# A change to a kernel

A Trainium2 kernel in raw Bass. Each change is traced through the code before it is run; then its result is given, and at the end why.

## The inputs

From the reference program:

~~~python
D_MODEL = 1024
BATCH = 1
SEQ = 512
DEPTH = 2
HEAD_DIM = 128
RET_HEADS = 4
MOBA_HEADS = 4
FOX_HEADS = 8
RET_WIDTH = RET_HEADS * HEAD_DIM
MOBA_WIDTH = MOBA_HEADS * HEAD_DIM
FOX_WIDTH = FOX_HEADS * HEAD_DIM
RET_CHUNK = 128
MOBA_BLOCK = 256
MOBA_TOPK = 3
MOBA_Q_CHUNK = 32
FOX_Q_BLOCK = 128
N_REL_BUCKETS = 32
REL_MAX_DISTANCE = 128
ROPE_BASE = 10000.0
RMS_EPS = 1e-6
GN_EPS = 1e-5
NEG = -1e30
FFN_HIDDEN = ((8 * D_MODEL + 3 * 256 - 1) // (3 * 256)) * 256
N_EVEN = (DEPTH + 1) // 2
N_ODD = DEPTH // 2
EVEN_IN = 4 * RET_WIDTH + 3 * MOBA_WIDTH
ODD_IN = 3 * FOX_WIDTH + FOX_HEADS
kernel_name = "hybrid_retention_moba_fox_block"
_drawn_inputs = setup_inputs
def setup_inputs(seed: int = 0) -> dict:
    key = jax.random.key(seed)
    ks = jax.random.split(key, 15)
    f32 = jnp.float32
    def w(k, shape, fan_in):
        return jax.random.normal(k, shape, f32) * (fan_in ** -0.5)
    def gain(k, shape):
        return 1.0 + 0.05 * jax.random.normal(k, shape, f32)
    return {
        "x": jax.random.normal(ks[0], (BATCH, SEQ, D_MODEL), f32),
        "rel_bias": 0.5 * jax.random.normal(ks[1], (N_REL_BUCKETS, MOBA_HEADS), f32),
        "norm_mix_pre": gain(ks[2], (DEPTH, D_MODEL)),
        "norm_mix_post": gain(ks[3], (DEPTH, D_MODEL)),
        "norm_ffn_pre": gain(ks[4], (DEPTH, D_MODEL)),
        "norm_ffn_post": gain(ks[5], (DEPTH, D_MODEL)),
        "even_w_in": w(ks[6], (N_EVEN, D_MODEL, EVEN_IN), D_MODEL),
        "even_gn": gain(ks[7], (N_EVEN, RET_WIDTH)),
        "even_w_out": w(ks[8], (N_EVEN, RET_WIDTH + MOBA_WIDTH, D_MODEL), RET_WIDTH + MOBA_WIDTH),
        "odd_w_in": w(ks[9], (N_ODD, D_MODEL, ODD_IN), D_MODEL),
        "odd_b_forget": 2.0 + 0.5 * jax.random.normal(ks[10], (N_ODD, FOX_HEADS), f32),
        "odd_w_out": w(ks[11], (N_ODD, FOX_WIDTH, D_MODEL), FOX_WIDTH),
        "ffn_w_in": w(ks[12], (DEPTH, D_MODEL, 2 * FFN_HIDDEN), D_MODEL),
        "ffn_w_out": w(ks[13], (DEPTH, FFN_HIDDEN, D_MODEL), FFN_HIDDEN),
    }
def setup_inputs(seed=0):
    import zlib
    import numpy as np
    out = dict(_drawn_inputs(seed))
    spreads = {}
    factors = {}
    for name, (base, spread) in spreads.items():
        noise = np.random.default_rng([zlib.crc32(name.encode()), seed]).standard_normal(out[name].shape)
        drawn = base * np.exp(spread * noise) if base else spread * noise
        out[name] = __import__('jax').numpy.asarray(drawn.astype(out[name].dtype))
    for name, factor in factors.items():
        out[name] = (out[name] * factor).astype(out[name].dtype)
    return out
~~~

## The kernel

This version passes the check below. Parts that the changes do not touch are left out, as marked.

~~~python
from contextlib import ExitStack
import numpy as np
import concourse.bass as bass
from concourse import mybir
F32 = mybir.dt.float32
F32R = mybir.dt.float32r
BF16 = mybir.dt.bfloat16
ALU = mybir.AluOpType
ACT = mybir.ActivationFunctionType
AX_X = mybir.AxisListType.X
P = 128
SEQ, DIM, HEAD = 512, 1024, 128
TILES = SEQ // P
KT = DIM // P
RET, MOBA, FOX = 4, 4, 8
HIDDEN = 2816
FT = HIDDEN // P
BUCKETS = 32
MOBA_BLOCK, MOBA_TOPK = 256, 3
assert SEQ // MOBA_BLOCK <= MOBA_TOPK
NEG = -1e30
RMS_EPS, GN_EPS = 1e-6, 1e-5
SCALE = HEAD ** -0.5
DIFFS = SEQ + P
QUERY_ORDER = (3, 0, 2, 1)
RING = 8
AHEAD = 4
CHUNK = 1024
# ... lines 29 to 35 left out
QK1 = FOUT0 + FT
GATE1 = QK1 + 2 * FOX
V1 = GATE1 + 1
OUT1 = V1 + 8
FIN1 = OUT1 + 8
FOUT1 = FIN1 + 2 * FT
N_CHUNKS = FOUT1 + FT
AFTER = [QK0, FIN0, QK1, FIN1, N_CHUNKS]
def build(nc, x_in, weights, norms, gn_gain, rel_bias, forget_bias, ident_in, mask_in, decay_in,
          rotary_in, onehot_in, select_in, out):
    x_tiles = x_in.rearrange("(t p) d -> t p d", p=P)
    out_tiles = out.rearrange("(t p) d -> t p d", p=P)
    bias_rows = nc.dram_tensor("bias_rows", [MOBA, P, DIFFS], F32, kind="Internal")
    with ExitStack() as ctx:
        def sb(name, shape, dt=F32):
            return ctx.enter_context(nc.sbuf_tensor(name, shape, dt))
        def sem(name):
            return ctx.enter_context(nc.semaphore(name))
        arena_at = (nc.sbuf_base + 31) // 32 * 32 + 32
        sb("arena", [P, 90 * 256 + 8])
        def arena(name, shape, kib, dt=F32):
            return nc.alloc_sbuf_tensor_at(name, shape, dt, offset=arena_at + kib * 1024)
        ret_qk = arena("ret_qk", [P, 2 * RET, SEQ], 0)
# ... lines 59 to 62 left out
        decay = arena("decay", [P, RET, SEQ], 56)
        rel = arena("rel", [P, MOBA, SEQ], 64)
        gn = arena("gn", [P, RET * HEAD], 72)
        probs_t = arena("probs_t", [P, 2, TILES, SEQ], 74)
        rotary = arena("rotary", [P, 2, SEQ], 74)
        turned = arena("turned", [P, SEQ], 78)
        onehot = arena("onehot", [P, DIFFS], 80)
        bias_row = arena("bias_row", [P, DIFFS], 83)
        rel_table = arena("rel_table", [P, MOBA], 86)
        fox_qk = arena("fox_qk", [P, 2 * FOX, SEQ], 0)
        fox_v = arena("fox_v", [P, TILES, FOX * HEAD], 32)
        minus_f = arena("minus_f", [P, FOX, SEQ], 48)
        select = arena("select", [P, FOX * P], 64)
        select_r = arena("select_r", [P, FOX * P], 68, F32R)
        f_hi = arena("f_hi", [P, SEQ], 72, F32R)
        f_lo = arena("f_lo", [P, SEQ], 74, F32R)
        gate_work = arena("gate_work", [P, 5, SEQ], 78)
        prod_hi = arena("prod_hi", [P, FT, SEQ], 0, F32R)
        prod_lo = arena("prod_lo", [P, FT, SEQ], 44, F32R)
        x = sb("x", [P, TILES, DIM])
        h_hi = sb("h_hi", [P, KT, SEQ], F32R)
        h_lo = sb("h_lo", [P, KT, SEQ], F32R)
        raw_at = (nc.sbuf_base + 31) // 32 * 32
        w_raw = sb("w_raw", [P, RING, CHUNK])
        w_lo = nc.alloc_sbuf_tensor_at("w_lo", [P, RING, CHUNK], F32R, offset=raw_at)
# ... lines 88 to 94 left out
        ident = sb("ident", [P, P])
# ... lines 96 to 101 left out
        minus_max, row_sum, row_rec = (sb(n, [P, units]) for n in ("minus_max", "row_sum", "row_rec"))
        forget_b = sb("forget_b", [P, 1])
        ps = ctx.enter_context(nc.psum_tensor("ps", [P, 8, SEQ], F32))
        raw_landed = [sem(f"raw_landed{i}") for i in range(RING)]
        hi_done, lo_done, chunk_used = sem("hi_done"), sem("lo_done"), sem("chunk_used")
        x_landed = [sem(f"x_landed{t}") for t in range(TILES)]
        ident_landed, tables_landed = sem("ident_landed"), sem("tables_landed")
        rel_in_landed, rotary_landed = sem("rel_in_landed"), sem("rotary_landed")
        gain_pre_landed, gain_post_landed = sem("gain_pre_landed"), sem("gain_post_landed")
        select_landed, select_ready = sem("select_landed"), sem("select_ready")
        y_done, post_summed, post_rstd, x_updated = (
            sem(n) for n in ("y_done", "post_summed", "post_rstd", "x_updated"))
        pre_summed, pre_rstd, normed, h_turned, h_hi_done, h_ready = (
            sem(n) for n in ("pre_summed", "pre_rstd", "normed", "h_turned", "h_hi_done", "h_ready"))
        evacuated, turned_parts = sem("evacuated"), sem("turned_parts")
        gate_done, gate_scaled = sem("gate_done"), sem("gate_scaled")
        moba_v_done, moba_v_read = sem("moba_v_done"), sem("moba_v_read")
        v_done, fox_v_read = sem("v_done"), sem("fox_v_read")
        rel_rows_done, rel_copied, rel_stored, rel_landed = (
            sem(n) for n in ("rel_rows_done", "rel_copied", "rel_stored", "rel_landed"))
        forget_logit, forget_log, f_ready, f_spread = (
            sem(n) for n in ("forget_logit", "forget_log", "f_ready", "f_spread"))
        ret_scored, ret_decayed, ret_out, ret_centred, ret_summed, ret_rstd, ret_normed, ret_y = (
            sem(n) for n in ("ret_scored", "ret_decayed", "ret_out", "ret_centred", "ret_summed",
                             "ret_rstd", "ret_normed", "ret_y"))
        scored, logits, exped, probs, probs_turned, probs_t_ready = (
            sem(n) for n in ("scored", "logits", "exped", "probs", "probs_turned", "probs_t_ready"))
        head_done, head_hi, head_ready = sem("head_done"), sem("head_hi"), sem("head_ready")
        silu_done, product_done, product_hi, product_ready = (
            sem(n) for n in ("silu_done", "product_done", "product_hi", "product_ready"))
        vec_step, act_step, pool_step = sem("vec_step"), sem("act_step"), sem("pool_step")
        last_summed = sem("last_summed")
        stored = sem("stored")
        block = ctx.enter_context(nc.Block())
        def cols(t, n=1):
            return slice(t * P, (t + n) * P)
        @block.sync
        def _(sp):
            sp.dma_start(x[:, 0], x_tiles[0]).then_inc(x_landed[0], 16)
            sp.dma_start(x[:, 1], x_tiles[1]).then_inc(x_landed[1], 16)
            sp.dma_start(onehot[0:BUCKETS + 1, :], onehot_in).then_inc(rel_in_landed, 16)
            sp.dma_start(rel_table[0:BUCKETS + 1, :], rel_bias).then_inc(rel_in_landed, 16)
            sp.dma_start(w_raw[:, 0], weights[0]).then_inc(raw_landed[0], 16)
# ... lines 145 to 148 left out
            sp.dma_start(w_raw[:, 3], weights[3]).then_inc(raw_landed[3], 16)
            sp.dma_start(rotary[:], rotary_in).then_inc(rotary_landed, 16)
            for i in range(AHEAD, RING):
                sp.dma_start(w_raw[:, i], weights[i]).then_inc(raw_landed[i], 16)
# ... lines 153 to 166 left out
        def _(pool):
            steps = [0]
            def low(c, group=0):
                pool.wait_ge(hi_done, group * RING + (c + 1))
                nc.gpsimd.tensor_tensor(w_lo[:, c % RING], w_raw[:, c % RING],
                                        w_hi[:, c % RING].bitcast(F32), ALU.subtract).then_inc(lo_done, 1)
            def lows(c0, c1):
                n = (c1 - c0) // RING
# ... lines 175 to 179 left out
                for c in range(c0, c1):
                    low(c)
            def own(ins):
                steps[0] += 1
                ins.then_inc(pool_step, 1)
                pool.wait_ge(pool_step, steps[0])
            def rstd(to, of, size, eps, done):
                own(nc.gpsimd.tensor_scalar(of, of, 1.0 / size, eps, ALU.mult, ALU.add))
                nc.gpsimd.tensor_tensor(to, of, minus_half[:, 0:of.shape[1]], ALU.pow).then_inc(done, 1)
            def post_rstds(b, t):
                q = 4 * (b - 1) + t
                if b:
                    pool.wait_ge(post_summed, q + 1)
                    rstd(rstd_post[:, q:q + 1], sum_post[:, q:q + 1], DIM, RMS_EPS, post_rstd)
            def pre_rstds(b, t):
                q = 4 * b + t
                if b < 4:
                    pool.wait_ge(pre_summed, q + 1)
                    rstd(rstd_pre[:, q:q + 1], sum_pre[:, q:q + 1], DIM, RMS_EPS, pre_rstd)
            def boundary(b):
                for t in range(2):
                    post_rstds(b, t)
                    pre_rstds(b, t)
                post_rstds(b, 2)
                if b == 0:
                    low(0)
                    low(1)
                pre_rstds(b, 2)
                post_rstds(b, 3)
                if b == 0:
                    low(2)
                pre_rstds(b, 3)
                if b == 0:
                    low(3)
# ... lines 214 to 248 left out
        def _(act):
            steps = [0]
            def own(ins):
                steps[0] += 1
                ins.then_inc(act_step, 1)
                act.wait_ge(act_step, steps[0])
            def high(c, group=0):
                act.wait_ge(raw_landed[c % RING], group * 16 + 16 * (c // RING + 1))
                nc.scalar.activation(w_hi[:, c % RING], w_raw[:, c % RING], ACT.Copy).then_inc(hi_done, 1)
            def highs(c0, c1):
                n = (c1 - c0) // RING
                if n > 1:
                    with nc.scalar.Fori(0, n) as g:
                        for i in range(RING):
                            high(c0 + i, g)
                    c0 += n * RING
                for c in range(c0, c1):
                    high(c)
# ... lines 267 to 291 left out
            def turned_high(b, t):
                act.wait_ge(h_turned, 4 * b + t + 1)
                nc.scalar.activation(h_hi[:, :, cols(t)],
                                     ps[:, 2 * t:2 * t + 2, :].rearrange("p a (k s) -> p (a k) s", s=P),
                                     ACT.Copy).then_inc(h_hi_done, 1)
            def boundary(b):
                def sums(t, post, pre):
                    if post and b:
                        sum_post_squares(b, t)
                    if pre and b < 4:
                        sum_pre_squares(b, t)
                sums(0, True, True)
                sums(1, True, True)
                sums(2, True, False)
                if b == 0:
                    high(0)
                if b < 4:
                    turned_high(b, 0)
                    turned_high(b, 1)
                if b == 0:
                    high(1)
                    high(2)
                sums(2, False, True)
                if b == 0:
                    high(3)
                sums(3, True, True)
                if b < 4:
                    turned_high(b, 2)
                    turned_high(b, 3)
                if 0 < b < 3:
                    act.wait_ge(normed, 4 * b + 4)
                    act.dma_start(gain_pre[:], norms[b + 1, 0].partition_broadcast(P)).then_inc(gain_pre_landed, 16)
                if 0 < b < 4:
                    act.wait_ge(x_updated, 4 * b)
                    act.dma_start(gain_post[:], norms[b, 1].partition_broadcast(P)).then_inc(gain_post_landed, 16)
            def head_high(hd):
                act.wait_ge(head_done, hd + 1)
                nc.scalar.activation(h_hi[:, hd % KT, :], ps[:, 5 + 2 * (hd % 2), :], ACT.Copy).then_inc(head_hi, 1)
            def attention(heads, unit0, head0, also={}):
                n_units = TILES * heads
                for n in range(n_units + 7):
                    if n < n_units:
                        u, i = unit0 + n, QUERY_ORDER[n % TILES]
                        act.wait_ge(logits, u + 1)
                        nc.scalar.activation(work[:, n % 4, 0:(i + 1) * P], work[:, n % 4, 0:(i + 1) * P],
                                             ACT.Exp, bias=minus_max[:, u:u + 1], scale=-1.0,
                                             accum_out=row_sum[:, u:u + 1]).then_inc(exped, 1)
                    m = n - 3
                    if 0 <= m < n_units:
                        h, i, u = m // TILES, QUERY_ORDER[m % TILES], unit0 + m
                        act.wait_ge(probs_turned, u + 1)
                        if h >= 2:
                            act.wait_ge(head_done, head0 + h - 1)
                        elif unit0 == 0:
                            act.wait_ge(ret_out, RET - 1 + h)
                        nc.scalar.activation(probs_t[:, h % 2, 0:i + 1, cols(i)],
                                             ps[:, 4 + 2 * (u % 2), 0:(i + 1) * P].rearrange("p (j q) -> p j q", q=P),
                                             ACT.Copy).then_inc(probs_t_ready, 1)
                    m = n - 6
                    if m >= 0 and m % TILES == 3:
                        head_high(head0 + m // TILES)
                    if n in also:
                        also[n]()
            def ffn(c0, tile0):
                def pair(p, gate_bank, group=0, step=0):
                    at = group * step
                    c = c0 + 2 * p
                    high(c + AHEAD + 2, group)
                    high(c + AHEAD + 3, group)
                    act.wait_ge(chunk_used, group * RING + (c + 2))
                    if tile0 + p >= 2:
                        act.wait_ge(product_done, at + (tile0 + p - 1))
                    nc.scalar.activation(work[:, p % 2, :], ps[:, gate_bank, :], ACT.Silu).then_inc(silu_done, 1)
                    act.wait_ge(product_done, at + (tile0 + p + 1))
                    nc.scalar.activation(prod_hi[:, at + p, :] if step else prod_hi[:, p, :],
                                         work[:, 2 + p % 2, :], ACT.Copy).then_inc(product_hi, 1)
                high(c0 + AHEAD)
                high(c0 + AHEAD + 1)
                pair(0, 0)
                pair(1, 2)
                with nc.scalar.Fori(0, (FT - 2) // 4) as g:
                    for p in range(2, 6):
                        pair(p, 1 + 4 * (p % 2), g, 4)
            act.dma_start(ident[:], ident_in).then_inc(ident_landed, 16)
            act.dma_start(gain_pre[:], norms[0, 0].partition_broadcast(P)).then_inc(gain_pre_landed, 16)
            boundary(0)
            act.dma_start(decay[:], decay_in).then_inc(tables_landed, 16)
            act.dma_start(gn[:], gn_gain.partition_broadcast(P)).then_inc(tables_landed, 16)
            act.dma_start(masks[:], mask_in).then_inc(tables_landed, 16)
            act.dma_start(forget_b[0:FOX, :], forget_bias).then_inc(tables_landed, 16)
            highs(QK0 + AHEAD, QK0 + 12)
            act.wait_ge(rel_copied, 1)
            act.dma_start(bias_rows.ap(), bias_row[0:MOBA, :].unsqueeze(1).to_broadcast([MOBA, P, DIFFS])).then_inc(rel_stored, 16)
            highs(QK0 + 12, RV0 + 4)
            act.wait_ge(rel_stored, 16)
# ... lines 387 to 391 left out
            def squares_of(h):
                act.wait_ge(ret_centred, h + 1)
                for t in range(TILES):
                    n = TILES * h + t
                    if n:
                        act.wait_ge(ret_summed, n)
                    nc.scalar.activation(squares[:, 0:P], ret_y_rows[:, h, cols(t)], ACT.Square,
                                         accum_out=gn_sum[:, n:n + 1]).then_inc(ret_summed, 1)
            def copy_moba_v(t):
                if t < TILES - 1:
                    act.wait_ge(moba_v_done, t + 1)
                else:
                    act.wait_ge(chunk_used, OUT0)
                nc.scalar.activation(moba_v[:, t, :], ps[:, 5 + 2 * (t % 2), :], ACT.Copy).then_inc(moba_v_read, 1)
# ... lines 406 to 410 left out
            def last_squares():
                squares_of(3)
                copy_moba_v(3)
            def load_gains():
                act.wait_ge(head_done, RET)
                act.dma_start(gain_post[:], norms[0, 1].partition_broadcast(P)).then_inc(gain_post_landed, 16)
                act.dma_start(gain_pre[:], norms[1, 0].partition_broadcast(P)).then_inc(gain_pre_landed, 16)
            attention(MOBA, 0, RET, {
                1: lambda: copy_moba_v(2), 2: last_squares, 4: lambda: head_high(0),
                5: lambda: head_high(1), 7: lambda: head_high(2), 8: lambda: head_high(3),
                9: lambda: high(OUT0 + 3), 14: load_gains})
            highs(OUT0 + 4, FIN0 + AHEAD)
            boundary(1)
            ffn(FIN0, 0)
            highs(FOUT0 + AHEAD + 2, QK1 + AHEAD)
            boundary(2)
            act.dma_start(select[0:FOX, :], select_in).then_inc(select_landed, 16)
            highs(QK1 + AHEAD, GATE1 + 7)
            act.wait_ge(forget_logit, 1)
            own(nc.scalar.activation(gate_work[0:FOX, 3, :], gate_work[0:FOX, 2, :], ACT.Exp))
            nc.scalar.activation(gate_work[0:FOX, 2, :], gate_work[0:FOX, 3, :], ACT.Ln, bias=1.0).then_inc(forget_log, 1)
            highs(GATE1 + 7, OUT1 + 6)
            def copy_v(*tiles):
                for t in tiles:
                    if t < TILES - 1:
                        act.wait_ge(v_done, t + 1)
                    else:
                        act.wait_ge(chunk_used, OUT1)
                    nc.scalar.activation(fox_v[:, t, SEQ:2 * SEQ], ps[:, 4 + t, :], ACT.Copy).then_inc(fox_v_read, 1)
            attention(FOX, TILES * MOBA, KT, {2: lambda: copy_v(0, 2), 3: lambda: copy_v(1, 3)})
            highs(OUT1 + 6, FIN1 + AHEAD)
# ... lines 442 to 459 left out
        def _(vec):
            steps = [0]
            def own(ins):
                steps[0] += 1
                ins.then_inc(vec_step, 1)
                vec.wait_ge(vec_step, steps[0])
            def post(b, t):
# ... lines 467 to 474 left out
                own(nc.vector.scalar_tensor_tensor(
                    out=row, in0=ps[:, 2 * t:2 * t + 2, :].rearrange("p a s -> p (a s)"),
                    scalar=rstd_post[:, q:q + 1], in1=gain_post[:], op0=ALU.mult, op1=ALU.mult))
                nc.vector.tensor_tensor(x[:, t], x[:, t], row, ALU.add).then_inc(x_updated, 1)
            def pre(b, t):
                q = 4 * b + t
# ... lines 481 to 487 left out
                nc.vector.scalar_tensor_tensor(
                    out=row, in0=x[:, t], scalar=rstd_pre[:, q:q + 1], in1=gain_pre[:],
                    op0=ALU.mult, op1=ALU.mult).then_inc(normed, 1)
            def turned_low(b, t):
                vec.wait_ge(h_hi_done, 4 * b + t + 1)
                nc.vector.tensor_tensor(
                    h_lo[:, :, cols(t)], ps[:, 2 * t:2 * t + 2, :].rearrange("p a (k s) -> p (a k) s", s=P),
                    h_hi[:, :, cols(t)].bitcast(F32), ALU.subtract).then_inc(h_ready, 1)
            def boundary(b):
                if b in (2, 4):
                    vec.wait_ge(product_ready, FT * b // 2)
                if b:
                    post(b, 0)
                if b < 4:
                    pre(b, 0)
                if b:
                    post(b, 1)
                if b < 4:
                    pre(b, 1)
                    turned_low(b, 0)
                if b:
                    post(b, 2)
                if b < 4:
                    turned_low(b, 1)
                if b == 0:
                    vec.wait_ge(rel_rows_done, 2)
                    nc.vector.tensor_copy(bias_row[0:MOBA, :].rearrange("h (a s) -> h a s", a=2),
                                          ps[0:MOBA, 6:8, 0:DIFFS // 2]).then_inc(rel_copied, 1)
                if b < 4:
                    pre(b, 2)
                if b:
                    post(b, 3)
                if b < 4:
                    pre(b, 3)
                    turned_low(b, 2)
                    turned_low(b, 3)
            def evacuate(to, bank, scale=None):
                if scale is None:
                    ins = nc.vector.tensor_copy(to, ps[:, bank, :])
                else:
                    ins = nc.vector.tensor_scalar(to, ps[:, bank, :], scale, None, ALU.mult)
                ins.then_inc(evacuated, 1)
            def head_low(hd):
                vec.wait_ge(head_hi, hd + 1)
                nc.vector.tensor_tensor(h_lo[:, hd % KT, :], ps[:, 5 + 2 * (hd % 2), :],
                                        h_hi[:, hd % KT, :].bitcast(F32), ALU.subtract).then_inc(head_ready, 1)
            def attention(heads, unit0, head0, table, also={}):
                n_units = TILES * heads
                for n in range(n_units + 8):
                    if n < n_units:
                        u, h, i = unit0 + n, n // TILES, QUERY_ORDER[n % TILES]
                        vec.wait_ge(scored, u + 1)
                        if n >= 4:
                            vec.wait_ge(probs_turned, u - 3)
                        nc.vector.tensor_tensor_reduce(
                            work[:, n % 4, 0:(i + 1) * P], ps[:, u % 4, 0:(i + 1) * P], table(h, i),
                            -1.0, float(np.finfo(np.float32).max), ALU.add, ALU.min,
                            minus_max[:, u:u + 1]).then_inc(logits, 1)
                    m = n - 1
                    if 0 <= m < n_units:
                        u, i = unit0 + m, QUERY_ORDER[m % TILES]
                        vec.wait_ge(exped, u + 1)
                        own(nc.vector.reciprocal(row_rec[:, u:u + 1], row_sum[:, u:u + 1]))
                        nc.vector.tensor_scalar(work[:, m % 4, 0:(i + 1) * P], work[:, m % 4, 0:(i + 1) * P],
                                                row_rec[:, u:u + 1], None, ALU.mult).then_inc(probs, 1)
                    m = n - 7
                    if m >= 0 and m % TILES == 3:
                        head_low(head0 + m // TILES)
                    if n in also:
                        also[n]()
            def ffn(c0, tile0):
                def pair(p, up_bank, group=0, step=0):
                    at = group * step
                    vec.wait_ge(silu_done, at + (tile0 + p + 1))
                    if tile0 + p >= 2:
                        vec.wait_ge(product_ready, at + (tile0 + p - 1))
                    nc.vector.tensor_tensor(work[:, 2 + p % 2, :], work[:, p % 2, :], ps[:, up_bank, :],
                                            ALU.mult).then_inc(product_done, 1)
                    vec.wait_ge(product_hi, at + (tile0 + p + 1))
                    tile = at + p if step else p
                    nc.vector.tensor_tensor(prod_lo[:, tile, :], work[:, 2 + p % 2, :],
                                            prod_hi[:, tile, :].bitcast(F32), ALU.subtract).then_inc(product_ready, 1)
                pair(0, 1)
                pair(1, 3)
                with nc.vector.Fori(0, (FT - 2) // 2) as g:
                    pair(2, 3, g, 2)
                    pair(3, 7, g, 2)
            boundary(0)
            vec.wait_ge(rotary_landed, 16)
            for i in range(2 * RET):
                vec.wait_ge(chunk_used, QK0 + i + 1)
                to, bank = ret_qk[:, i, :], ps[:, i % 4, :]
                nc.vector.tensor_tensor(to, bank, rotary[:, 0, :], ALU.mult).then_inc(turned_parts, 1)
                if i:
                    vec.wait_ge(evacuated, i)
                nc.vector.tensor_tensor(turned[0:64, :], ps[64:128, i % 4, :], rotary[64:128, 1, :],
                                        ALU.mult).then_inc(turned_parts, 1)
                nc.vector.tensor_tensor(turned[64:128, :], ps[0:64, i % 4, :], rotary[0:64, 1, :],
                                        ALU.mult).then_inc(turned_parts, 1)
                vec.wait_ge(turned_parts, 3 * (i + 1))
                nc.vector.tensor_tensor(to, to, turned[:], ALU.add).then_inc(evacuated, 1)
            for i in range(2 * MOBA):
                vec.wait_ge(chunk_used, QK0 + 2 * RET + i + 1)
# ... lines 591 to 596 left out
            def decays(h):
                for j in range(TILES):
                    vec.wait_ge(ret_scored, 4 * h + j + 1)
                    if h >= 2:
                        vec.wait_ge(ret_out, h - 1)
                    nc.vector.tensor_tensor(probs_t[:, h % 2, j, 0:SEQ - j * P], ps[:, j, 0:SEQ - j * P],
                                            decay[:, h, 0:SEQ - j * P], ALU.mult).then_inc(ret_decayed, 1)
            def by_tile(row):
                return row.rearrange("p (t d) -> p t d", d=HEAD)
            def centre(h):
                bank, mean = by_tile(ps[:, 4 + 2 * (h % 2), :]), gn_mean[:, 4 * h:4 * h + 4]
                vec.wait_ge(ret_out, h + 1)
                own(nc.vector.tensor_reduce(mean, bank, AX_X, ALU.add))
                own(nc.vector.tensor_scalar(mean, mean, 1.0 / HEAD, None, ALU.mult))
                nc.vector.tensor_tensor(by_tile(ret_y_rows[:, h, :]), bank, mean.unsqueeze(2).to_broadcast([P, TILES, HEAD]),
                                        ALU.subtract).then_inc(ret_centred, 1)
            def norm(h):
                y = by_tile(ret_y_rows[:, h, :])
                vec.wait_ge(ret_rstd, h + 1)
                vec.wait_ge(ret_centred, h + 1)
                nc.vector.tensor_tensor(
                    y, y, gn_rstd[:, 4 * h:4 * h + 4].unsqueeze(2).to_broadcast([P, TILES, HEAD]),
                    ALU.mult).then_inc(ret_normed, 1)
            for h in range(RET):
                decays(h)
# ... lines 622 to 628 left out
            boundary(1)
            ffn(FIN0, 0)
            boundary(2)
            first = 2 * (RET + MOBA) + TILES
            for scale, g0 in ((SCALE, 0), (None, FOX // 4)):
                with nc.vector.Fori(g0, g0 + FOX // 4) as g:
                    for i in range(4):
                        vec.wait_ge(chunk_used, g * 4 + (QK1 + i + 1))
                        evacuate(fox_qk[:, g * 4 + i, :], i, scale)
            vec.wait_ge(select_landed, 16)
            nc.vector.tensor_copy(select_r[0:FOX, :], select[0:FOX, :]).then_inc(select_ready, 1)
            z, low, neg, one, total = (gate_work[0:FOX, n, :] for n in range(5))
            vec.wait_ge(chunk_used, GATE1 + 1)
            own(nc.vector.tensor_scalar(z, ps[0:FOX, 4, :], forget_b[0:FOX, :], None, ALU.add))
            own(nc.vector.tensor_copy(low, ps[32:32 + FOX, 4, :]))
            own(nc.vector.tensor_tensor(z, z, low, ALU.add))
            own(nc.vector.tensor_scalar(low, z, 0.0, None, ALU.min))
            nc.vector.scalar_tensor_tensor(out=neg, in0=low, scalar=2.0, in1=z, op0=ALU.mult,
                                           op1=ALU.subtract).then_inc(forget_logit, 1)
            vec.wait_ge(forget_log, 1)
            own(nc.vector.tensor_tensor(z, low, neg, ALU.subtract))
            own(nc.vector.memset(one, 1.0))
            own(nc.vector.tensor_tensor_scan(total, one, z, 0.0, ALU.mult, ALU.add))
            own(nc.vector.tensor_copy(f_hi[0:FOX, :], total))
            nc.vector.tensor_tensor(f_lo[0:FOX, :], total, f_hi[0:FOX, :].bitcast(F32), ALU.subtract).then_inc(f_ready, 1)
            vec.wait_ge(chunk_used, V1 + 4)
            for t in range(TILES):
                evacuate(fox_v[:, t, 0:SEQ], t)
            for h in range(FOX):
                vec.wait_ge(f_spread, h + 1)
                evacuate(minus_f[:, h, :], h % TILES)
            attention(FOX, TILES * MOBA, KT, lambda h, i: minus_f[:, h, 0:(i + 1) * P])
            boundary(3)
            ffn(FIN1, FT)
            vec.wait_ge(product_ready, 2 * FT)
            for t in range(TILES - 1):
                post(4, t)
            vec.wait_ge(x_updated, 14)
            for half in range(2):
                at = slice(half * SEQ, (half + 1) * SEQ)
# ... lines 669 to 671 left out
            for half in range(2):
                at = slice(half * SEQ, (half + 1) * SEQ)
                nc.vector.scalar_tensor_tensor(
                    out=x[:, TILES - 1, at], in0=work[:, 2 + half, :], scalar=rstd_post[:, 15:16],
                    in1=x[:, TILES - 1, at], op0=ALU.mult, op1=ALU.add).then_inc(x_updated, 1)
        @block.tensor
        def _(pe):
            mm = nc.tensor.matmul
            def exact(to, held, moved, start, stop):
                mm(to, held[0], moved[0], start=start, stop=False)
                mm(to, held[0], moved[1], start=False, stop=False)
                return mm(to, held[1], moved[0], start=False, stop=stop)
            def column_chunk(c, bank, at=slice(0, SEQ)):
                for k in range(KT):
                    last = exact(ps[:, bank, at], [w[:, c % RING, cols(k)] for w in (w_hi, w_lo)],
                                 [h[:, k, at] for h in (h_hi, h_lo)], k == 0, k == KT - 1)
                return last
            def row_chunk(c, k0, n_k, banks, tiles=range(TILES), source=(h_hi, h_lo), done=None):
                for kk in range(2):
                    k = k0 + kk
                    for t in tiles:
                        last = exact(ps[:, banks[t], :], [s[:, k, cols(t)] for s in source],
                                     [w[:, c % RING, kk * SEQ:(kk + 1) * SEQ] for w in (w_hi, w_lo)],
                                     k == 0, k == n_k - 1)
                        if done is not None and k == n_k - 1 and t < TILES - 1:
                            last.then_inc(done, 1)
                return last
# ... lines 699 to 706 left out
            def first_columns(b):
# ... lines 708 to 716 left out
                for i in range(AHEAD):
                    column_chunk(c0 + i, i, slice(SEQ // 2, SEQ)).then_inc(chunk_used, 1)
            def rows(c0, n, n_k, banks, source=(h_hi, h_lo), ready=None, k0=0):
                for i in range(n):
                    if ready is not None:
                        ready(k0 + 2 * i + 1)
                    pe.wait_ge(lo_done, c0 + i + 1)
                    row_chunk(c0 + i, k0 + 2 * i, n_k, banks, source=source).then_inc(chunk_used, 1)
            def last_rows(b, k0, n_k, banks, source=(h_hi, h_lo)):
                c0 = AFTER[b] - 4
                for t in range(TILES):
# ... lines 728 to 738 left out
            def filler(heads, unit0, c0):
                def tile(t):
                    if t == 0:
                        pe.wait_ge(logits, unit0 + TILES * heads)
                        pe.wait_ge(lo_done, c0 + 1)
                    row_chunk(c0, 0, KT, halves[0], (t,))
                last = TILES * heads
                return {last + 1: lambda: tile(0), last + 2: lambda: tile(1)}
            def project_out(b, c0, head0):
                def ready(k):
                    pe.wait_ge(head_ready, head0 + k + 1)
                row_chunk(c0, 0, KT, halves[0], (2, 3)).then_inc(chunk_used, 1)
                rows(c0 + 1, 3, KT, halves[0], ready=ready, k0=2)
                last_rows(b, 0, KT, halves[1])
            def ffn(b, c_in, c_out, tile0):
                first_columns(b)
                with nc.tensor.Fori(0, (2 * FT - AHEAD) // RING) as g:
                    for i in range(RING):
                        p = (AHEAD + i) // 2
                        pe.wait_ge(product_done, g * 4 + (tile0 + p - 1 + i % 2))
                        pe.wait_ge(lo_done, g * RING + (c_in + AHEAD + i + 1))
                        column_chunk((c_in + AHEAD + i) % RING, 2 * (i % 4) + 1).then_inc(chunk_used, 1)
                def ready(k):
                    pe.wait_ge(product_ready, tile0 + k + 1)
                source = (prod_hi, prod_lo)
                rows(c_out, FT // 2, FT, halves[0], source, ready)
                rows(c_out + FT // 2, FT // 2 - 4, FT, halves[1], source)
                last_rows(b + 1, FT - 8, FT, halves[1], source)
            def attention(heads, unit0, head0, q, k, v, masked, also={}, part=None):
                n_units = TILES * heads
                for n in range(n_units + 6 if part != 0 else TILES):
                    if n < n_units and (n >= TILES or part != 1):
                        u, h, i = unit0 + n, n // TILES, QUERY_ORDER[n % TILES]
                        if n >= 4:
                            pe.wait_ge(logits, u - 3)
                        elif masked:
                            pe.wait_ge(evacuated, first + 2 * FOX + TILES + TILES + n + 1)
                        else:
                            pe.wait_ge(ret_decayed, 4 * (RET - 1) + n + 1)
                        last = mm(ps[:, u % 4, 0:(i + 1) * P], q[:, h, cols(i)], k[:, h, 0:(i + 1) * P],
                                  start=True, stop=True)
                        if masked:
                            last = mm(ps[:, u % 4, cols(i)], masks[:, 0:P], masks[:, P:2 * P],
                                      start=False, stop=True, skip_group_check=True)
                        last.then_inc(scored, 1)
                    if part == 0:
                        continue
                    m = n - 3
                    if 0 <= m < n_units:
                        u, i = unit0 + m, QUERY_ORDER[m % TILES]
                        pe.wait_ge(probs, u + 1)
                        if u >= 2:
                            pe.wait_ge(probs_t_ready, u - 1)
                            if masked and m < 2:
                                pe.wait_ge(fox_v_read, m + 1)
                        else:
                            pe.wait_ge(ret_centred, RET - 1 + u)
                        for j in range(i + 1):
                            last = nc.tensor.transpose(ps[:, 4 + 2 * (u % 2), cols(j)],
                                                       work[:, m % 4, cols(j)], ident[:])
                        last.then_inc(probs_turned, 1)
                    m = n - 5
                    if m >= 0 and m % TILES == 3:
                        h, hd = m // TILES, head0 + m // TILES
                        pe.wait_ge(probs_t_ready, unit0 + m + 1)
                        if hd >= 2:
                            pe.wait_ge(head_ready, hd - 1)
                        if hd == KT:
                            pe.wait_ge(fox_v_read, TILES)
                        for j in range(TILES):
                            last = mm(ps[:, 5 + 2 * (hd % 2), j * P:SEQ], v[:, j, h * HEAD:(h + 1) * HEAD],
                                      probs_t[:, h % 2, j, j * P:SEQ], start=j == 0, stop=j == TILES - 1)
                        last.then_inc(head_done, 1)
                    if n in also:
                        also[n]()
            pe.wait_ge(ident_landed, 16)
            def warm(n):
                for _ in range(n):
                    mm(ps[:, 7, 0:P], ident[:], ident[:], start=True, stop=True)
# ... lines 818 to 822 left out
            for half in range(2):
                mm(ps[0:MOBA, 6 + half, 0:DIFFS // 2], rel_table[0:BUCKETS + 1, :],
                   onehot[0:BUCKETS + 1, half * (DIFFS // 2):(half + 1) * (DIFFS // 2)],
                   start=True, stop=True).then_inc(rel_rows_done, 1)
            first_columns(0)
            for c in range(QK0 + AHEAD, RV0):
                pe.wait_ge(evacuated, c - QK0 - 3)
                pe.wait_ge(lo_done, c + 1)
                column_chunk(c, (c - QK0) % 4).then_inc(chunk_used, 1)
            rows(RV0, 4, KT, [4, 5, 6, 7])
            pe.wait_ge(evacuated, RV0)
            rows(RG0, 4, KT, [0, 1, 2, 3])
            pe.wait_ge(evacuated, RV0 + TILES)
# ... lines 836 to 846 left out
            def ret_scores(h):
                for j in range(TILES):
                    if h >= 1:
                        pe.wait_ge(ret_decayed, 4 * (h - 1) + j + 1)
                    else:
                        pe.wait_ge(gate_done, j + 1)
                    mm(ps[:, j, 0:SEQ - j * P], ret_qk[:, RET + h, cols(j)], ret_qk[:, h, j * P:SEQ],
                       start=True, stop=True).then_inc(ret_scored, 1)
            def ret_output(h):
                pe.wait_ge(ret_decayed, 4 * h + 4)
# ... lines 857 to 881 left out
            def last_output():
                moba_values(2)
                ret_output(3)
# ... lines 885 to 892 left out
            for c in range(QK1 + AHEAD, GATE1):
                pe.wait_ge(evacuated, first + c - QK1 - 3)
                pe.wait_ge(lo_done, c + 1)
                column_chunk(c, (c - QK1) % 4).then_inc(chunk_used, 1)
            pe.wait_ge(lo_done, GATE1 + 1)
            for k in range(KT):
                mm(ps[:, 4, :], w_hi[:, GATE1 % RING, cols(k)], h_hi[:, k, :], start=k == 0, stop=False)
                last = mm(ps[:, 4, :], w_hi[:, GATE1 % RING, cols(k)], h_lo[:, k, :], start=False, stop=k == KT - 1)
            last.then_inc(chunk_used, 1)
            pe.wait_ge(evacuated, first + 2 * FOX)
            rows(V1, 4, KT, [0, 1, 2, 3])
            pe.wait_ge(f_ready, 1)
            pe.wait_ge(select_ready, 1)
            def spread(h):
                pe.wait_ge(evacuated, first + 2 * FOX + h + 1)
                mm(ps[:, h % TILES, :], select_r[0:FOX, cols(h)], f_hi[0:FOX, :], start=True, stop=False)
                mm(ps[:, h % TILES, :], select_r[0:FOX, cols(h)], f_lo[0:FOX, :],
                   start=False, stop=True).then_inc(f_spread, 1)
            def fox(part):
                attention(FOX, TILES * MOBA, KT, fox_qk[:, 0:FOX], fox_qk[:, FOX:2 * FOX], fox_v, True,
                          filler(FOX, TILES * MOBA, OUT1), part)
            for i in range(3):
                rows(V1 + 4 + i, 1, KT, [4, 5, 6, 7], k0=2 * i)
                for h in ((0, 1), (2, 3), (4, 5, 6, 7))[i]:
                    spread(h)
            fox(0)
            pe.wait_ge(lo_done, V1 + 8)
            row_chunk(V1 + 7, 6, KT, [4, 5, 6, 7], done=v_done).then_inc(chunk_used, 1)
            fox(1)
            project_out(3, OUT1, KT)
            ffn(3, FIN1, FOUT1, FT)
def constants():
    f32 = np.float32
    ident = np.eye(P, dtype=f32)
    mask = np.where(np.arange(P)[None, :] > np.arange(P)[:, None], NEG, 0.0)
    gap = np.arange(SEQ)[None, :] - np.arange(P)[:, None]
    log_g = np.log1p(-(2.0 ** (-5.0 - np.arange(RET))))
    decay = np.where(gap[:, None, :] >= 0, np.exp(log_g[None, :, None] * np.maximum(gap, 0)[:, None, :]), 0.0)
    inv = np.power(f32(10000.0), -np.arange(0, HEAD, 2, dtype=f32) / f32(HEAD)).astype(f32)
    angle = (np.arange(SEQ, dtype=f32)[None, :] * inv[:, None]).astype(f32).astype(np.float64)
    cos, sin = np.cos(angle), np.sin(angle)
    rotary = np.stack([np.concatenate([cos, cos]), np.concatenate([sin, -sin])], axis=1)
    rel = SEQ - 1 - np.arange(DIFFS)
    n = np.maximum(rel, 0)
    exact = BUCKETS // 2
    large = exact + (np.log(np.maximum(n, 1).astype(f32) / exact) / np.log(128 / exact)
                     * (BUCKETS - exact)).astype(np.int32)
    bucket = np.where(n < exact, n, np.minimum(large, BUCKETS - 1))
    onehot = np.zeros((BUCKETS + 1, DIFFS), f32)
    onehot[bucket, np.arange(DIFFS)] = rel >= 0
    onehot[BUCKETS] = np.where(rel < 0, NEG, 0.0)
    select = -np.repeat(np.eye(FOX, dtype=f32), P, axis=1)
    return ident, mask, (decay * SCALE).astype(f32), rotary.astype(f32), onehot, select
def column_chunks(w):
    n = w.shape[1] // P
    return w.reshape(KT, P, n, P).transpose(2, 1, 0, 3).reshape(n, P, KT * P)
def row_chunks(w):
    k, n = w.shape[0] // (2 * P), w.shape[1] // SEQ
    return w.reshape(k, 2, P, n, SEQ).transpose(3, 0, 2, 1, 4).reshape(n * k, P, 2 * SEQ)
def ffn_chunks(w_in, w_out):
    both = np.stack([column_chunks(w_in[:, :HIDDEN]), column_chunks(w_in[:, HIDDEN:])], axis=1)
    return [both.reshape(2 * FT, P, CHUNK), row_chunks(w_out)]
def kernel(x, rel_bias, norm_mix_pre, norm_mix_post, norm_ffn_pre, norm_ffn_post, even_w_in, even_gn,
# ... lines 956 to 967 left out
        row_chunks(even[:, 4 * rw + 2 * mw:]), row_chunks(a(even_w_out)[0]),
        *ffn_chunks(ffn_in[0], ffn_out[0]),
        column_chunks(odd[:, :2 * fw]), column_chunks(gate), row_chunks(odd[:, 2 * fw:3 * fw]),
        row_chunks(a(odd_w_out)[0]),
        *ffn_chunks(ffn_in[1], ffn_out[1]),
    ])
    assert stream.shape == (N_CHUNKS, P, CHUNK)
    pre = [a(norm_mix_pre)[0], a(norm_ffn_pre)[0], a(norm_mix_pre)[1], a(norm_ffn_pre)[1]]
    post = [a(norm_mix_post)[0], a(norm_ffn_post)[0], a(norm_mix_post)[1], a(norm_ffn_post)[1]]
    ident, mask, decay, rotary, onehot, select = constants()
    arrays = {
        "x_in": a(x)[0],
        "weights": stream,
        "norms": np.stack([np.stack(pre), np.stack(post)], axis=1),
        "gn_gain": a(even_gn)[0],
        "rel_bias": np.concatenate([a(rel_bias), np.ones((1, MOBA), np.float32)]),
        "forget_bias": a(odd_b_forget)[0][:, None],
        "ident_in": ident,
        "mask_in": np.concatenate([ident, mask], axis=1).astype(ml_dtypes.bfloat16),
        "decay_in": decay,
        "rotary_in": rotary,
        "onehot_in": onehot,
        "select_in": select,
    }
    nc = bacc.Bacc("TRN2", target_bir_lowering=False, num_devices=1, dynamic_dma_scratch_size=1024)
    arrays = {n: np.ascontiguousarray(v) for n, v in arrays.items()}
    args = {n: nc.dram_tensor(n, v.shape, mybir.dt.from_np(v.dtype), kind="ExternalInput").ap()
            for n, v in arrays.items()}
    out = nc.dram_tensor("out", (SEQ, DIM), F32, kind="ExternalOutput").ap()
    build(nc, **args, out=out)
    result = run_bass_kernel_spmd(nc, [arrays], core_ids=[0])
    return result.results[0]["out"].reshape(1, SEQ, DIM)
~~~

## The check

Each version is built for the chip and then run in the instruction-level simulator with its race detector on. The run must end, and the outputs must be finite and agree with the reference within bounds. A version can fail by a data race, a semaphore race, a deadlock, NaN or inf, wrong values, a read of memory that it has not written, or a refusal by the build. The simulator fills memory that was never written with NaN and refuses most reads of bytes that still belong to an earlier tile.

## Change 1, to the kernel above

~~~diff
--- before.py
+++ after.py
@@ -42,10 +42,11 @@
 N_CHUNKS = FOUT1 + FT
 AFTER = [QK0, FIN0, QK1, FIN1, N_CHUNKS]
 def build(nc, x_in, weights, norms, gn_gain, rel_bias, forget_bias, ident_in, mask_in, decay_in,
-          rotary_in, onehot_in, select_in, out):
+          rotary_in, onehot_in, out):
     x_tiles = x_in.rearrange("(t p) d -> t p d", p=P)
     out_tiles = out.rearrange("(t p) d -> t p d", p=P)
     bias_rows = nc.dram_tensor("bias_rows", [MOBA, P, DIFFS], F32, kind="Internal")
+    forget_rows = nc.dram_tensor("forget_rows", [FOX, SEQ], F32, kind="Internal")
     with ExitStack() as ctx:
         def sb(name, shape, dt=F32):
             return ctx.enter_context(nc.sbuf_tensor(name, shape, dt))
@@ -72,10 +73,6 @@
         fox_qk = arena("fox_qk", [P, 2 * FOX, SEQ], 0)
         fox_v = arena("fox_v", [P, TILES, FOX * HEAD], 32)
         minus_f = arena("minus_f", [P, FOX, SEQ], 48)
-        select = arena("select", [P, FOX * P], 64)
-        select_r = arena("select_r", [P, FOX * P], 68, F32R)
-        f_hi = arena("f_hi", [P, SEQ], 72, F32R)
-        f_lo = arena("f_lo", [P, SEQ], 74, F32R)
         gate_work = arena("gate_work", [P, 5, SEQ], 78)
         prod_hi = arena("prod_hi", [P, FT, SEQ], 0, F32R)
         prod_lo = arena("prod_lo", [P, FT, SEQ], 44, F32R)
@@ -108,7 +105,6 @@
         ident_landed, tables_landed = sem("ident_landed"), sem("tables_landed")
         rel_in_landed, rotary_landed = sem("rel_in_landed"), sem("rotary_landed")
         gain_pre_landed, gain_post_landed = sem("gain_pre_landed"), sem("gain_post_landed")
-        select_landed, select_ready = sem("select_landed"), sem("select_ready")
         y_done, post_summed, post_rstd, x_updated = (
             sem(n) for n in ("y_done", "post_summed", "post_rstd", "x_updated"))
         pre_summed, pre_rstd, normed, h_turned, h_hi_done, h_ready = (
@@ -119,8 +115,8 @@
         v_done, fox_v_read = sem("v_done"), sem("fox_v_read")
         rel_rows_done, rel_copied, rel_stored, rel_landed = (
             sem(n) for n in ("rel_rows_done", "rel_copied", "rel_stored", "rel_landed"))
-        forget_logit, forget_log, f_ready, f_spread = (
-            sem(n) for n in ("forget_logit", "forget_log", "f_ready", "f_spread"))
+        forget_logit, forget_log, f_ready, f_stored, f_landed = (
+            sem(n) for n in ("forget_logit", "forget_log", "f_ready", "f_stored", "f_landed"))
         ret_scored, ret_decayed, ret_out, ret_centred, ret_summed, ret_rstd, ret_normed, ret_y = (
             sem(n) for n in ("ret_scored", "ret_decayed", "ret_out", "ret_centred", "ret_summed",
                              "ret_rstd", "ret_normed", "ret_y"))
@@ -424,12 +420,16 @@
             ffn(FIN0, 0)
             highs(FOUT0 + AHEAD + 2, QK1 + AHEAD)
             boundary(2)
-            act.dma_start(select[0:FOX, :], select_in).then_inc(select_landed, 16)
             highs(QK1 + AHEAD, GATE1 + 7)
             act.wait_ge(forget_logit, 1)
             own(nc.scalar.activation(gate_work[0:FOX, 3, :], gate_work[0:FOX, 2, :], ACT.Exp))
             nc.scalar.activation(gate_work[0:FOX, 2, :], gate_work[0:FOX, 3, :], ACT.Ln, bias=1.0).then_inc(forget_log, 1)
-            highs(GATE1 + 7, OUT1 + 6)
+            high(GATE1 + 7)
+            act.wait_ge(f_ready, 1)
+            act.dma_start(forget_rows.ap(), gate_work[0:FOX, 4, :]).then_inc(f_stored, 16)
+            act.wait_ge(f_stored, 16)
+            act.dma_start(minus_f[:], forget_rows.ap().partition_broadcast(P)).then_inc(f_landed, 16)
+            highs(GATE1 + 8, OUT1 + 6)
             def copy_v(*tiles):
                 for t in tiles:
                     if t < TILES - 1:
@@ -635,9 +635,7 @@
                     for i in range(4):
                         vec.wait_ge(chunk_used, g * 4 + (QK1 + i + 1))
                         evacuate(fox_qk[:, g * 4 + i, :], i, scale)
-            vec.wait_ge(select_landed, 16)
-            nc.vector.tensor_copy(select_r[0:FOX, :], select[0:FOX, :]).then_inc(select_ready, 1)
-            z, low, neg, one, total = (gate_work[0:FOX, n, :] for n in range(5))
+            z, low, neg, one, minus_total = (gate_work[0:FOX, n, :] for n in range(5))
             vec.wait_ge(chunk_used, GATE1 + 1)
             own(nc.vector.tensor_scalar(z, ps[0:FOX, 4, :], forget_b[0:FOX, :], None, ALU.add))
             own(nc.vector.tensor_copy(low, ps[32:32 + FOX, 4, :]))
@@ -646,17 +644,13 @@
             nc.vector.scalar_tensor_tensor(out=neg, in0=low, scalar=2.0, in1=z, op0=ALU.mult,
                                            op1=ALU.subtract).then_inc(forget_logit, 1)
             vec.wait_ge(forget_log, 1)
-            own(nc.vector.tensor_tensor(z, low, neg, ALU.subtract))
+            own(nc.vector.tensor_tensor(z, neg, low, ALU.subtract))
             own(nc.vector.memset(one, 1.0))
-            own(nc.vector.tensor_tensor_scan(total, one, z, 0.0, ALU.mult, ALU.add))
-            own(nc.vector.tensor_copy(f_hi[0:FOX, :], total))
-            nc.vector.tensor_tensor(f_lo[0:FOX, :], total, f_hi[0:FOX, :].bitcast(F32), ALU.subtract).then_inc(f_ready, 1)
+            nc.vector.tensor_tensor_scan(minus_total, one, z, 0.0, ALU.mult, ALU.add).then_inc(f_ready, 1)
             vec.wait_ge(chunk_used, V1 + 4)
             for t in range(TILES):
                 evacuate(fox_v[:, t, 0:SEQ], t)
-            for h in range(FOX):
-                vec.wait_ge(f_spread, h + 1)
-                evacuate(minus_f[:, h, :], h % TILES)
+            vec.wait_ge(f_landed, 16)
             attention(FOX, TILES * MOBA, KT, lambda h, i: minus_f[:, h, 0:(i + 1) * P])
             boundary(3)
             ffn(FIN1, FT)
@@ -772,7 +766,7 @@
                         if n >= 4:
                             pe.wait_ge(logits, u - 3)
                         elif masked:
-                            pe.wait_ge(evacuated, first + 2 * FOX + TILES + TILES + n + 1)
+                            pe.wait_ge(evacuated, first + 2 * FOX + n + 1)
                         else:
                             pe.wait_ge(ret_decayed, 4 * (RET - 1) + n + 1)
                         last = mm(ps[:, u % 4, 0:(i + 1) * P], q[:, h, cols(i)], k[:, h, 0:(i + 1) * P],
@@ -901,20 +895,10 @@
             last.then_inc(chunk_used, 1)
             pe.wait_ge(evacuated, first + 2 * FOX)
             rows(V1, 4, KT, [0, 1, 2, 3])
-            pe.wait_ge(f_ready, 1)
-            pe.wait_ge(select_ready, 1)
-            def spread(h):
-                pe.wait_ge(evacuated, first + 2 * FOX + h + 1)
-                mm(ps[:, h % TILES, :], select_r[0:FOX, cols(h)], f_hi[0:FOX, :], start=True, stop=False)
-                mm(ps[:, h % TILES, :], select_r[0:FOX, cols(h)], f_lo[0:FOX, :],
-                   start=False, stop=True).then_inc(f_spread, 1)
             def fox(part):
                 attention(FOX, TILES * MOBA, KT, fox_qk[:, 0:FOX], fox_qk[:, FOX:2 * FOX], fox_v, True,
                           filler(FOX, TILES * MOBA, OUT1), part)
-            for i in range(3):
-                rows(V1 + 4 + i, 1, KT, [4, 5, 6, 7], k0=2 * i)
-                for h in ((0, 1), (2, 3), (4, 5, 6, 7))[i]:
-                    spread(h)
+            rows(V1 + 4, 3, KT, [4, 5, 6, 7])
             fox(0)
             pe.wait_ge(lo_done, V1 + 8)
             row_chunk(V1 + 7, 6, KT, [4, 5, 6, 7], done=v_done).then_inc(chunk_used, 1)
@@ -941,8 +925,7 @@
     onehot = np.zeros((BUCKETS + 1, DIFFS), f32)
     onehot[bucket, np.arange(DIFFS)] = rel >= 0
     onehot[BUCKETS] = np.where(rel < 0, NEG, 0.0)
-    select = -np.repeat(np.eye(FOX, dtype=f32), P, axis=1)
-    return ident, mask, (decay * SCALE).astype(f32), rotary.astype(f32), onehot, select
+    return ident, mask, (decay * SCALE).astype(f32), rotary.astype(f32), onehot
 def column_chunks(w):
     n = w.shape[1] // P
     return w.reshape(KT, P, n, P).transpose(2, 1, 0, 3).reshape(n, P, KT * P)
@@ -974,7 +957,7 @@
     assert stream.shape == (N_CHUNKS, P, CHUNK)
     pre = [a(norm_mix_pre)[0], a(norm_ffn_pre)[0], a(norm_mix_pre)[1], a(norm_ffn_pre)[1]]
     post = [a(norm_mix_post)[0], a(norm_ffn_post)[0], a(norm_mix_post)[1], a(norm_ffn_post)[1]]
-    ident, mask, decay, rotary, onehot, select = constants()
+    ident, mask, decay, rotary, onehot = constants()
     arrays = {
         "x_in": a(x)[0],
         "weights": stream,
@@ -987,7 +970,6 @@
         "decay_in": decay,
         "rotary_in": rotary,
         "onehot_in": onehot,
-        "select_in": select,
     }
     nc = bacc.Bacc("TRN2", target_bir_lowering=False, num_devices=1, dynamic_dma_scratch_size=1024)
     arrays = {n: np.ascontiguousarray(v) for n, v in arrays.items()}
~~~

### Trace

1. The hunks, in order.
- Signature: `select_in` dropped; DRAM scratch `forget_rows` [8, 512] added.
- Arena: `select`, `select_r`, `f_hi`, `f_lo` removed; `minus_f` (48 to 64 KiB) and `gate_work` (78 to 88 KiB) stay.
- Semaphores: `select_landed`, `select_ready`, `f_spread` removed; `f_stored`, `f_landed` added.
- ScalarE: `select` load dropped; after `high(GATE1 + 7)` come a wait on `f_ready`, a store of `gate_work[0:FOX, 4, :]`, a wait on `f_stored`, and a broadcast load into `minus_f`.
- VectorE: operands of the subtract swapped; the scan raises `f_ready`; the eight `evacuate(minus_f...)` are replaced by `vec.wait_ge(f_landed, 16)`.
- TensorE: the masked wait becomes `first + 2 * FOX + n + 1`; `spread` and its waits go; `rows(V1 + 4, 3, KT, [4, 5, 6, 7])` replaces the loop.
- Host: `select` removed from constants and arrays.

2. Sign. After the Ln, `neg` (slot 2) holds ln(1 + exp(-|z|)) and `low` holds min(z, 0). The old code scanned `low - neg` and the selector negated it. The new code scans `neg - low`, which is the same negated sum in fp32. With `minus_f[p, h, s]` = `forget_rows[h, s]` on every partition, the table matches the old one.

3. Counts of `evacuated`. `first` = 2·8 + 4 = 20. The 16 `fox_qk` evacuations bring it to 36, and the four `evacuate(fox_v[:, t, 0:SEQ], t)` to 37, 38, 39, 40. The old code went on to 48; now it stops at 40. Score n writes bank `u % 4` with u = 16 + n, so bank n, and waits for 37 + n: n = 0 waits 37 (bank 0 read out), n = 3 waits 40 (bank 3). Each value is reached and names the right bank. The other printed waits on `evacuated` ask for 36 or less. Waits in `first_columns` and `last_rows` are left out.

4. `rows(V1 + 4, 3, ...)`: i = 0, 1, 2 give chunks V1+4, V1+5, V1+6 with k0 = 0, 2, 4, as the old loop gave. `row_chunk(V1 + 7, 6, ...)` ends the group at k = 7. `chunk_used` counts are unchanged.

5. Can ScalarE's new waits close a cycle? `f_ready` needs only `forget_log`, raised by the Ln ahead in ScalarE's queue, and three VectorE instructions. `high(GATE1 + 7)` is chunk V1+6 and needs its raw chunk, as it did in the old `highs`. `highs(GATE1 + 8, OUT1 + 6)` covers V1+7 to OUT1+5, 7 chunks, so n = 0 and the plain loop runs; the old call had 8 chunks, n = 1, also the plain loop. The `hi_done` sequence is the same. VectorE's wait on `f_landed` depends on nothing from TensorE past V1+6's slot being freed. No cycle appears.

6. The two DMAs. The store reads slot 4 after `act.wait_ge(f_ready, 1)`, which the scan itself raises. The load waits `act.wait_ge(f_stored, 16)`, the completion wait that the Trainium skill, DMA: Bandwidth & Descriptors, requires between a write and a later DMA reading it. Each DMA has its own semaphore, used once. Both sides are F32, so no cast. The source repeats across partitions, which is allowed, and each destination element is named once.

7. Are bytes 48 to 64 KiB free when the load lands? `prod_lo` spans 44 to 88 KiB and is read by the FFN output matmuls of layer 0. `f_ready` follows `vec.wait_ge(chunk_used, GATE1 + 1)`, raised by a matmul after all of those, and matmuls complete in program order. `fox_v` takes 4·1024·4 = 16384 bytes, 32 to 48 KiB, just below. The next writer, `prod_lo` in `ffn(FIN1, FT)`, comes after attention on VectorE. `probs_t` at 74 to 90 KiB covers slot 4 (86 to 88 KiB); ScalarE writes it only after passing `f_stored`. These close.

8. Waits that left with `spread`: `pe.wait_ge(f_ready, 1)`, `pe.wait_ge(select_ready, 1)` and the `evacuated` wait for 37 + h. All stood after `rows(V1, 4, ...)`. In the old loop, i = 0 ran `rows(V1 + 4, 1, ..., [4, 5, 6, 7])` before `spread(0)`, but after `pe.wait_ge(f_ready, 1)`. That wait is now gone, and the first matmul of chunk V1+4 writes `ps[:, 4, :]` with `start=True`.

9. Who reads bank 4 before that? The gate matmuls write `ps[:, 4, :]` and raise `chunk_used` to GATE1+1. VectorE then runs `tensor_scalar(z, ps[0:FOX, 4, :], ...)` and `tensor_copy(low, ps[32:32 + FOX, 4, :])`. They raise only `vec_step`. In the old code `f_ready` followed both through `own`, so TensorE's overwrite was ordered after them. Does any remaining wait do so?

10. TensorE's waits between the gate matmuls and chunk V1+4: `evacuated` ≥ 36, raised by the last `fox_qk` evacuation, which precedes the bank 4 reads in VectorE's queue; and `lo_done` ≥ V1+1 up to V1+5. The last is `low(V1 + 4)`, which waits `hi_done` ≥ V1+5, that is `high(V1 + 4)` = `high(GATE1 + 5)`. That call lies in `highs(QK1 + AHEAD, GATE1 + 7)`, which ends at GATE1+6 and stands before `act.wait_ge(forget_logit, 1)`. So this chain carries no word of VectorE's reads. `high(V1 + 4)` waits on `raw_landed`, whose slot held chunk V1−4, consumed before the gate chunk. The refill loop on the sync queue and part of `lows` are left out; the printed `low` waits only on `hi_done`.

11. The first `lo_done` that passes through `forget_logit` is for chunk GATE1+7 = V1+6, waited at i = 2. By then chunks V1+4 and V1+5 have already written bank 4. The first wait on 37, which would also cover the reads, comes only in `fox(0)`. So the write of `ps[:, 4, :]` by chunk V1+4 and VectorE's reads of partitions 0 to 7 and 32 to 39 of that bank have no ordering. Four chunks of 24 matmuls lie between, so in time VectorE very likely reads first, yet the missing edge exists on every schedule. The Trainium skill, PSUM — Partial Sum Buffer, says that two engines on one bank and quadrant must be kept apart by a semaphore.

12. Banks 5 to 7 for the same rows: their last printed readers are `turned_high` and `turned_low` at boundary 2; `turned_low(2, 3)` precedes the evacuations counted to 36 and itself waits on `h_hi_done`. These are covered.

13. Weighing. Values, counts and the new DMA chain hold; the riskiest new access, the load into `minus_f`, is closed by `f_stored` and `f_landed`. The removed `pe.wait_ge(f_ready, 1)` also guarded bank 4, and nothing printed replaces it. The forecast is a data race on PSUM bank 4 between the matmul of chunk V1+4 and VectorE's reads of the gate logits, met before the FoX attention starts.

Verdict before the run: it fails with a data race (chance of passing: 9 in 100).

### Result

The version failed with a data race.

~~~text
PsumBankConflict: PSUM bank conflict (core 0): PE WRITE(ps) and the earlier DVE READ(ps) both use PSUM bank 4, partitions 0-31, and nothing orders them: the earlier instruction is DVE instruction #250 and engine PE is only synchronized with DVE instructions through #249.
Prior Instruction I-2104 : DVE TensorScalarPtr wait:S[chunk_used]>=119 out=[dt.float32@gate_work_66_set:[[2560, 8], [1, 512]]] in=[dt.float32@ps_set+2048:[[4096, 8], [1, 512]], dt.float32@forget_b_set:[[1, 8], [1, 1]]] op0=AluOpType.add reverse0=False op1=AluOpType.bypass reverse1=False apply_transpose=False is_tensor_scalar_addr=False is_scalar_tensor_tensor=False is_tensor_tensor_scan=False negate_second_output=False  update:S[vec_step]++1
Current Instruction I-5502 :  PE Matmult wait:S[lo_done]>=124 out=[dt.float32@ps_set+2048:[[4096, 128], [1, 512]]] in=[dt.float32r@w_hi_set+3072:[[8192, 128], [1, 512]], dt.float32r@h_hi_set:[[4096, 128], [1, 128]]] start_tensor_calc=True stop_tensor_calc=False tile_size=(128, 128) tile_position=(0, 0) 
~~~

## Trying a fix

Steps 8 to 11 found it. DVE #250 is the `z` read behind `chunk_used` 119 (GATE1 + 1); the PE write behind `lo_done` 124 (V1 + 5) opens chunk V1+4. TensorE needs `forget_logit`, raised after both bank 4 reads, before that chunk.

~~~diff
--- before.py
+++ after.py
@@ -899,4 +899,5 @@
                 attention(FOX, TILES * MOBA, KT, fox_qk[:, 0:FOX], fox_qk[:, FOX:2 * FOX], fox_v, True,
                           filler(FOX, TILES * MOBA, OUT1), part)
+            pe.wait_ge(forget_logit, 1)
             rows(V1 + 4, 3, KT, [4, 5, 6, 7])
             fox(0)
~~~

`forget_logit` rises after both reads of bank 4, each completed through `own`, so the wait orders partitions 0 to 7 and 32 to 39 alike. It needs only the gate matmuls, already issued ahead of it by TensorE, so no cycle forms. The semaphore rises once, and a second waiter changes no count. What remains is a fault hidden behind this stop, chiefly around the broadcast into `minus_f`; its printed waits appear complete. Chance of passing: 92 in 100.

The patched version passed the check.

The pass confirms that the added wait orders TensorE's overwrite after VectorE's two bank 4 reads, and no second fault showed; the patched version was not run on a chip. It cures the fault. It also waits for the short SBUF arithmetic between those reads and the increment, and gives up any overlap of chunk V1+4 with it. The rest of the change stays.

## Why change 1 failed

The rule comes from the Trainium skill, PSUM — Partial Sum Buffer: two engines that use one bank and quadrant need a semaphore between them. Before the change `pe.wait_ge(f_ready, 1)` gave that order, since `f_ready` was raised after both reads in VectorE's queue; it protected bank 4 as well as `f_hi` and `f_lo`.

On a chip an overlap would raise the collision error or lose the logits. The 96 matmuls of `rows(V1, 4, ...)` in between make an overlap unlikely but do not order it (not run).

The trace in hindsight. Steps 8 to 11 decided it, and they hold. One sentence of step 5 was off: `f_landed` also depends, through `forget_logit`, on the gate chunk V1−1 (`chunk_used` ≥ GATE1 + 1), which comes after chunk V1−2, the previous holder of V1+6's slot; its conclusion that no cycle forms still holds. Step 10 rested partly on the left-out refill loop and `lows`; the message shows that they add no ordering here. Steps 3 and 12 rested partly on left-out lines. The patched version passed in the simulator, which supports steps 2 to 7 and 12 for the check.

To carry over. When a block is removed from an engine's queue, take each wait that leaves with it and ask what else it ordered: here, for the next matmul into each PSUM bank, name the semaphore that still follows the last read or write of that bank, in the same quadrants, by another engine.
